# A change to a kernel

A Trainium2 kernel in raw Bass. Each change is traced through the code before it is run; then its result is given, and at the end why.

## The inputs

From the reference program:

~~~python
D_MODEL = 1024
BATCH = 1
SEQ = 1024
DEPTH = 2
CTX_LEN = 256
GRID_W = 64
D_MIX = D_MODEL
N_GROUPS = 4
GROUP_W = D_MIX // N_GROUPS
HEAD_DIM = 64
GROUP_HEADS = GROUP_W // HEAD_DIM
NORM_EPS = 1e-6
CONV_W = GROUP_W
MLA_HEADS = GROUP_HEADS
MLA_NOPE = HEAD_DIM
MLA_ROPE = HEAD_DIM // 2
MLA_QK = MLA_NOPE + MLA_ROPE
MLA_V = HEAD_DIM
MLA_W = MLA_HEADS * MLA_V
KV_RANK = D_MODEL // 8
ROPE_BASE = 10000.0
Q_BLOCK = 128
RWKV_HEADS = GROUP_HEADS
RWKV_N = HEAD_DIM
RWKV_W = GROUP_W
DECAY_LORA = 64
ICLR_LORA = 64
GATE_LORA = 128
RWKV_GN_EPS = 64e-5
RET_HEADS = GROUP_HEADS
RET_DK = HEAD_DIM
RET_DV = HEAD_DIM
RET_W = GROUP_W
RET_CHUNK = 128
RET_THETA_BASE = 10000.0
N_EXP = 16
CAP_FACTOR = 2
EXP_FF = D_MODEL
COLS_CONV = 3 * CONV_W
COLS_MLA = MLA_HEADS * MLA_QK + KV_RANK + MLA_ROPE
COLS_RWKV = 3 * RWKV_W + DECAY_LORA + ICLR_LORA + GATE_LORA
COLS_RET = 4 * RET_W
IN_COLS = COLS_CONV + COLS_MLA + COLS_RWKV + COLS_RET
~~~

The reference program's inputs, by name, type and shape:

~~~text
x: float32 [1, 1024, 1024]
c: float32 [1, 1024]
ctx: float32 [1, 256, 1024]
c_ctx: float32 [1024]
w_ada: float32 [2, 1024, 6144]
b_ada: float32 [2, 6144]
g_norm1: float32 [2, 1024]
g_norm2: float32 [2, 1024]
w_in: float32 [2, 1024, 3360]
w_out: float32 [2, 1024, 1024]
conv_w: float32 [2, 3, 256]
g_out_conv: float32 [2, 256]
g_kv_norm: float32 [2, 128]
w_uk: float32 [2, 128, 256]
w_uv: float32 [2, 128, 256]
g_q_norm: float32 [2, 96]
g_k_norm: float32 [2, 96]
g_out_mla: float32 [2, 256]
rwkv_mu: float32 [2, 1024]
rwkv_w0: float32 [2, 2, 256]
rwkv_w2: float32 [2, 2, 64, 256]
rwkv_a0: float32 [2, 2, 256]
rwkv_a2: float32 [2, 2, 64, 256]
rwkv_g2: float32 [2, 128, 256]
rwkv_k_k: float32 [2, 256]
rwkv_k_a: float32 [2, 256]
rwkv_r_k: float32 [2, 256]
g_ln_x: float32 [2, 256]
g_ret_norm: float32 [2, 256]
w_router: float32 [2, 1024, 16]
b_router: float32 [2, 16]
w_gate: float32 [2, 16, 1024, 1024]
w_up: float32 [2, 16, 1024, 1024]
w_down: float32 [2, 16, 1024, 1024]
~~~

## The kernel

This version passes the check below. Parts that the changes do not touch are left out, as marked.

~~~python
from contextlib import ExitStack
import numpy as np
import concourse.bass as bass
from concourse import mybir
ALU = mybir.AluOpType
ACT = mybir.ActivationFunctionType
F32 = mybir.dt.float32
I32 = mybir.dt.int32
U32 = mybir.dt.uint32
AX_X = mybir.AxisListType.X
P = 128
D = 1024
KT = D // P
CTX, SEQ = 256, 1024
# ... lines 15 to 21 left out
HD = 64
H = 4
# ... lines 24 to 26 left out
NE, FF = 16, 1024
CAPX, CAPC = 2 * SEQ // NE, 2 * CTX // NE
# ... lines 29 to 40 left out
    def up(self, n=1):
        self.made += n
        return self.sem, n
    def at(self, k):
        return self.sem, self.base + k
# ... lines 46 to 64 left out
def linker(eng, sig):
    def link(ins):
        ins.then_inc(*sig.up())
        eng.wait_ge(sig.sem, sig.made)
    return link
# ... lines 70 to 74 left out
    after, from_ = i[:, None] % CH > j[None, :], i[:, None] % CH >= j[None, :]
# ... lines 76 to 93 left out
    sc = HD ** -0.5
# ... lines 95 to 108 left out
    tok = np.arange(SEQ, dtype=f)
# ... lines 110 to 141 left out
        self.nc, self.g, self.I, self.blocks, self.bank, self.ring = nc, g, I, blocks, bank, ring
# ... lines 143 to 145 left out
        self.rows = self.bias
        sg = g.sg
        self.w_in, self.b_in = [sg(f"mod_in{i}") for i in range(ring)], sg("mod_bias_in")
        self.summed, self.used, self.ready, self.stored = sg("mod_mm"), sg("mod_used"), sg("mod_ready"), sg("stored")
# ... lines 150 to 161 left out
    def product(self, pe, j):
        b, k = divmod(j, MOD_LOADS)
        pe.wait_ge(*self.w_in[j % self.ring].at(16 * (j // self.ring + 1)))
        if k == 0 and b:
            pe.wait_ge(*self.used.at(b))
        for q in range(4):
            ins = self.nc.tensor.matmul(self.g.ps[32 * q:32 * q + 32, self.bank, :], self.g.cond[:, k], self.w[:, j % self.ring, q],
                                        start=(k == 0), stop=(k == KT - 1))
        ins.then_inc(*self.summed.up())
# ... lines 171 to 183 left out
    sg, ps, hT = g.sg, g.ps, g.hT
    with ExitStack() as cx:
        sb = Bufs(nc, cx, f"n{l}")
# ... lines 187 to 194 left out
        first, NW, RW = l == 0, 4, 3
# ... lines 196 to 203 left out
        tr, ev_a, ev_d, coef, chain = sg("transposed"), sg("evac_a"), sg("evac_d"), sg("coef"), sg("dve_chain")
# ... lines 205 to 348 left out
def stage_project(nc, g, I, l, M, need_ctx):
    sg, ps, hT, yT = g.sg, g.ps, g.hT, g.yT
# ... lines 351 to 368 left out
    NB, RW, RO = 6, 3, 6
# ... lines 370 to 373 left out
        sb = Bufs(nc, cx, f"p{l}")
# ... lines 375 to 380 left out
        cw, go, gm = sb("cw", [P, 3, 2]), sb("go", [P, 2]), sb("gm", [P, 2])
        w_in = [sg(f"w_slot{i}") for i in range(RW)]
        st = [sg(f"out_slot{i}") for i in range(RO)]
        mm, ev, small, chain = sg("mm_done"), [sg("evac_a"), sg("evac_d")], sg("small_in"), sg("dve_chain")
# ... lines 385 to 572 left out
    sg, ps, hT = g.sg, g.ps, g.hT
# ... lines 574 to 578 left out
        sb = Bufs(nc, cx, f"m{l}")
# ... lines 580 to 595 left out
        small, tabs_in, chain = sg("small_in"), sg("mla_tabs"), sg("dve_chain")
# ... lines 597 to 819 left out
def stage_mla_attend(nc, g, I, l, S, need_ctx):
    sg, ps, yT = g.sg, g.ps, g.yT
# ... lines 822 to 840 left out
    with ExitStack() as cx:
        sb = Bufs(nc, cx, f"a{l}")
# ... lines 843 to 849 left out
        chain, pw_in = sg("dve_chain"), sg("rw_g")
        sc, mxd, ex, tg = sg("at_sc"), sg("at_mx"), sg("at_ex"), sg("at_st")
        te_a, te_d, pv, ote = sg("evac_a"), sg("evac_d"), sg("at_pv"), sg("at_ote")
        otr, od, ytr, ye = sg("at_otr"), sg("at_od"), sg("transposed"), sg("at_ye")
# ... lines 854 to 858 left out
        with nc.Block() as block:
# ... lines 860 to 928 left out
            def _(dve):
                link = linker(dve, chain)
                for s in range(NU + 8):
# ... lines 932 to 936 left out
                    if s < NU:
                        dve.wait_ge(*sc.at(s + 1))
                        b = SB[s % 2]
                        src = ps[:, b:b + 3, :].rearrange("p b n -> p (b n)")[:, 0:units[s][2] * P]
# ... lines 941 to 950 left out
            def _(act):
                for s in range(NU + 8):
# ... lines 953 to 962 left out
                    if s < NU:
                        act.wait_ge(*mxd.at(s + 1))
                        b = SB[s % 2]
                        src = ps[:, b:b + 3, :].rearrange("p b n -> p (b n)")[:, 0:units[s][2] * P]
# ... lines 967 to 985 left out
def stage_retention(nc, g, I, l, R_rwkv, need_ctx):
    sg, ps, yT = g.sg, g.ps, g.yT
    t_first = 0 if need_ctx else NCT
    with ExitStack() as cx:
        sb = Bufs(nc, cx, f"r{l}")
# ... lines 991 to 1003 left out
        dm = sb("dm", [P, H, P])
# ... lines 1005 to 1013 left out
        z_in, small, chain = [sg(f"w_slot{i}") for i in range(2)], sg("small_in"), sg("dve_chain")
# ... lines 1015 to 1149 left out
        sg.settle(stage_over=False)
        sc, ptd, om, sqd, od, ytr, ye, sbd = (sg(n) for n in ("at_sc", "at_ex", "at_pv", "at_ote", "normed", "transposed", "evac_a", "rt_sb"))
# ... lines 1152 to 1277 left out
def bank(ps, b, w):
    return ps[:, b:b + (w + 511) // 512, :].rearrange("p b n -> p (b n)")[:, 0:w]
def stage_rwkv_prep(nc, g, I, l, R, p):
    sg, ps, M = g.sg, g.ps, R["M"]
# ... lines 1282 to 1289 left out
    NB = 2 * NT
    DBANKS, RING = ((6, 7), (3, 4)), ((0, 1), (2, 5))
    bkd, dm, cd, rm, ru, rs = ([sg(f"rw_{n}{d}") for d in range(2)] for n in ("bkd", "dmm", "cmp", "spr", "rmul", "rsub"))
# ... lines 1293 to 1295 left out
    sqd, wm, am, ssm, acted, gxd, gd, exd, chain = (sg(n) for n in ("sq_done", "rw_wm", "rw_am", "rw_ssm", "evac_a", "rw_gx",
# ... lines 1297 to 1304 left out
    with nc.Block() as block:
# ... lines 1306 to 1318 left out
        def _(pe):
            def product(b, lhsT, rhs, spans):
                for s, (t0, tw) in enumerate(spans):
                    ins = nc.tensor.matmul(ps[:, b + s, 0:tw], lhsT, rhs[:, t0:t0 + tw], start=True, stop=True)
                return ins
# ... lines 1324 to 1478 left out
def stage_rwkv_scan(nc, g, I, l, R, p, need_ctx):
    sg, ps, M, yT = g.sg, g.ps, R["M"], g.yT
# ... lines 1481 to 1485 left out
    with ExitStack() as cx:
        sb = Bufs(nc, cx, f"s{l}{p}")
# ... lines 1488 to 1495 left out
        S = [sb(f"S{d}", [P, 3, CH]) for d in DD]
# ... lines 1497 to 1501 left out
        p1, um, nl, ts, tx = sig("p1"), sig("um"), sig("nl"), sig("ts"), sig("tx")
        xm, xe, tm, wm, we, mv, mve = sig("xm"), sig("xe"), sig("tm"), sig("wm"), sig("we"), sig("mv"), sig("mve")
        umm, ue, smm, su, ye = sig("umm"), sig("ue"), sig("smm"), sig("su"), sig("ye")
        chain = sg("dve_chain")
# ... lines 1506 to 1512 left out
        def rows(d, s, a):
            return BT[0 if a == 3 else d][:, order[d][s], a]
        with nc.Block() as block:
# ... lines 1516 to 1623 left out
            def _(dve):
# ... lines 1625 to 1652 left out
                def masked(d, s):
                    dve.wait_ge(*p1[d].at(s + 1))
                    nc.vector.tensor_tensor(UM[d][:, s % 2].rearrange("p h a n -> p h (a n)"), ps[:, LV[d]:LV[d] + 2, 0:4 * CH],
                                            R["masks"][:, d].rearrange("p a n -> p (a n)").unsqueeze(1).broadcast_to([P, 2, 4 * CH]),
                                            ALU.mult).then_inc(*um[d].up())
# ... lines 1658 to 1699 left out
            def _(pool):
                for s in range(NT):
# ... lines 1702 to 1710 left out
                    for v in range(NLV):
                        for d in DD:
                            pool.wait_ge(*um[d].at(s + 1))
# ... lines 1714 to 1718 left out
            def _(act):
# ... lines 1720 to 1725 left out
                def x_out(d, s, v):
                    act.wait_ge(*xm[d].at(s * NLV + v + 1))
                    nc.scalar.copy(X[d][:].rearrange("p u n -> p (u n)"), ps[:, LV[d], 0:P]).then_inc(*xe[d].up())
                def mv_out(d, s):
                    act.wait_ge(*mv[d].at(s + 1))
                    nc.scalar.copy(MV[d][:], ps[:, LV[d] + 1, 0:P]).then_inc(*mve[d].up())
# ... lines 1732 to 1743 left out
def load_w_out(sp, g, I, l, k, done):
    sp.dma_start(g.M[:, k, 0:D], I["w_out"][l, k * P:(k + 1) * P]).then_inc(*done.up(16))
def stage_rwkv_out(nc, g, I, l, R, need_ctx):
    sg, ps, M = g.sg, g.ps, R["M"]
# ... lines 1748 to 1752 left out
    with ExitStack() as cx:
        sb = Bufs(nc, cx, f"ro{l}")
        br = sb("br", [P, 2, P])
        eps = sb("eps", [P, 1])
        mm, ycd, sqd, brd, lnd, bond, chain = (sg(n) for n in ("mm_done", "normed", "sq_done", "coef", "ln_done", "rw_g", "dve_chain"))
        w_in = sg("small_in")
        with nc.Block() as block:
            @block.sync
            def _(sp):
                for k in W_EARLY:
                    load_w_out(sp, g, I, l, k, w_in)
                sp.wait_ge(*w_in.at(16 * len(W_EARLY)))
# ... lines 1765 to 1828 left out
def stage_out(nc, g, I, l, need_ctx):
    sg, ps, yT = g.sg, g.ps, g.yT
    tiles = list(range(0 if need_ctx else NCT, NT))
    with ExitStack() as cx:
        sb = Bufs(nc, cx, f"o{l}")
        rows = sb("rows", [P, 2, 3, D])
# ... lines 1835 to 1839 left out
        h2 = sb("h2", [P, 2, D])
        hT2 = sb("hT2", [P, KT, P])
# ... lines 1842 to 1850 left out
        w_in, small, x_in, chain = sg("w_slot2"), sg("small_in"), [sg(f"w_slot{i}") for i in range(2)], sg("dve_chain")
        om, xd, sqd, hd, tr, te = sg("mm_done"), sg("coef"), sg("sq_done"), sg("normed"), sg("transposed"), sg("evac_a")
        lm, lgd, exd, afd, at, ae = sg("ro_lm"), sg("ro_lg"), sg("ro_ex"), sg("ro_aff"), sg("ro_at"), sg("ro_ae")
        xs, hs = [sg(f"out_slot{i}") for i in range(2)], [sg(f"out_slot{2 + i}") for i in range(2)]
        with nc.Block() as block:
            @block.sync
            def _(sp):
                for k in W_LATE:
                    load_w_out(sp, g, I, l, k, w_in)
                for s in range(2):
                    for n, c in enumerate((2, 3, 4)):
                        sp.dma_start(rows[:, s, n], row(g.mod[l, s, c * D:(c + 1) * D])).then_inc(*small.up(16))
# ... lines 1863 to 1879 left out
            def _(pool):
                for n, t in enumerate(tiles):
                    ts = slice(n * P, (n + 1) * P)
                    pool.wait_ge(*xd.at(n + 1))
                    pool.dma_start(g.sum_rows(l)[ts], xo[:, n % 2]).then_inc(*xs[n % 2].up(16))
                    pool.wait_ge(*g.vr.at(n + 1))
                    nc.gpsimd.tensor_tensor(st[:, 1:2], st[:, 1:2], g.mhalf[:, 0:1], ALU.pow).then_inc(*g.rq.up())
                    pool.wait_ge(*hd.at(n + 1))
                    pool.dma_start(g.h2[ts], h2[:, n % 2]).then_inc(*hs[n % 2].up(16))
# ... lines 1889 to 1891 left out
            def _(pe):
                def proj(n, ks):
# ... lines 1894 to 1896 left out
                    for i in ks:
                        k = KO[i]
                        if n == 0 and k == W_LATE[0]:
                            pe.wait_ge(*w_in.at(16 * len(W_LATE)))
# ... lines 1901 to 1905 left out
                def turned(n):
                    pe.wait_ge(*hd.at(n + 1))
# ... lines 1908 to 1919 left out
                def by_expert(n):
                    pe.wait_ge(*afd.at(n + 1))
                    nc.tensor.transpose(ps[0:NE, 7, P:2 * P], ex[:], g.ident).then_inc(*at.up())
# ... lines 1923 to 1940 left out
            def _(dve):
# ... lines 1942 to 1945 left out
                def rows_out(n):
# ... lines 1947 to 1949 left out
                    if n >= 2:
                        dve.wait_ge(*xs[n % 2].at(16 * (n // 2)))
                    link(nc.vector.tensor_tensor(xo[:, n % 2], bank(ps, 2 * (n % 2), D), rows[:, s, 0], ALU.mult))
                    nc.vector.tensor_tensor(xo[:, n % 2], xo[:, n % 2], xi_[:, n % 2], ALU.add).then_inc(*xd.up())
                def second_norm(n):
                    s = 1 if tiles[n] < NCT else 0
                    dve.wait_ge(*sqd.at(n + 1))
                    nc.vector.tensor_scalar(st[:, 1:2], st[:, 0:1], 1.0 / D, EPS, ALU.mult, ALU.add).then_inc(*g.vr.up())
                    dve.wait_ge(*g.rq.at(n + 1))
                    if n >= 2:
                        dve.wait_ge(*hs[n % 2].at(16 * (n // 2)))
                    link(nc.vector.scalar_tensor_tensor(h2[:, n % 2], xo[:, n % 2], st[:, 1:2], rows[:, s, 2], ALU.mult, ALU.mult))
                    nc.vector.tensor_tensor(h2[:, n % 2], h2[:, n % 2], rows[:, s, 1], ALU.add).then_inc(*hd.up())
                def softmax(n):
# ... lines 1964 to 1966 left out
                    nc.vector.tensor_scalar(lg[:], lg[:], st[:, 2:3], None, ALU.subtract).then_inc(*lgd.up())
# ... lines 1968 to 1988 left out
            def _(act):
                N = len(tiles)
                for n in range(N + 1):
# ... lines 1992 to 1996 left out
                    if n >= 1:
                        act.wait_ge(*lgd.at(n))
                        nc.scalar.activation(ex[:], lg[:], ACT.Exp, accum_out=st[:, 3:4]).then_inc(*exd.up())
                    if n < N:
# ... lines 2001 to 2012 stand in the diff
    NP = 64 + NE if need_ctx else 32 + NE
    A, B, C = slice(0, NE), slice(32, 32 + NE), slice(64, 64 + NE)
    t0 = float(CTX if need_ctx else 0)
    with ExitStack() as cx:
        sb = Bufs(nc, cx, f"k{l}")
# ... lines 2018 to 2024 left out
        small, found, tr, te, fl, chain = sg("small_in"), sg("normed"), sg("transposed"), sg("evac_d"), sg("coef"), sg("dve_chain")
        with nc.Block() as block:
            @block.sync
            def _(sp):
                sp.dma_start(flip[:], g.C["flip"]).then_inc(*small.up(16))
                for j in range(MOE_RW):
                    load_expert_part(sp, g, I, l, j)
            @block.vector
            def _(dve):
                link = linker(dve, chain)
# ... lines 2035 to 2050 left out
                nc.vector.tensor_tensor(g.gate[:, 0], tt[:, 0, A], ps[:, 1, 0:NE], ALU.max)
                link(nc.vector.tensor_tensor(sel[:], tt[:, 0, A], ps[:, 1, 0:NE], ALU.is_ge))
                link(nc.vector.tensor_tensor(dif[:], tt[:, 1, A], ps[:, 1, NE:2 * NE], ALU.subtract))
                link(nc.vector.tensor_tensor(dif[:], dif[:], sel[:], ALU.mult))
                link(nc.vector.tensor_tensor(dif[:], dif[:], ps[:, 1, NE:2 * NE], ALU.add))
                nc.vector.tensor_copy(g.tok[:, 0], dif[:])
                if need_ctx:
                    nc.vector.tensor_copy(g.gate[0:CAPC, 1], tt[0:CAPC, 0, C])
                    nc.vector.tensor_copy(g.tok[0:CAPC, 1], tt[0:CAPC, 1, C])
                    for q in range(4):
                        nc.vector.tensor_scalar(g.tok4[32 * q:32 * q + 32], ps[32 * q:32 * q + 32, 2, 0:NE], 4.0, float(q), ALU.mult, ALU.add)
                    nc.vector.tensor_copy(g.gate4[:], ps[:, 2, NE:2 * NE])
            @block.tensor
            def _(pe):
                pe.wait_ge(*small.at(16))
                pe.wait_ge(*found.at(1))
                nc.tensor.transpose(ps[:, 0, 0:NP], val[:], g.ident[0:NP, 0:NP])
                nc.tensor.transpose(ps[:, 0, NP:2 * NP], idf[:], g.ident[0:NP, 0:NP]).then_inc(*tr.up())
                for q in range(4 if need_ctx else 0):
                    nc.tensor.matmul(ps[32 * q:32 * q + 32, 2, 0:NE], idf[C, 0:CAPC], g.ident[C, C], start=True, stop=True)
                    nc.tensor.matmul(ps[32 * q:32 * q + 32, 2, NE:2 * NE], val[C, 0:CAPC], g.ident[C, C], start=True, stop=True)
                pe.wait_ge(*te.at(1))
                for i in range(2):
                    ins = nc.tensor.matmul(ps[:, 1, i * NE:(i + 1) * NE], flip[:], tt[:, i, B], start=True, stop=True)
                ins.then_inc(*fl.up())
        sg.settle()
# ... lines 2077 to 2109 stand in the diff
                sp.dma_start(rows[:], row(g.mod[l, 0, 5 * D:6 * D])).then_inc(*small.up(16))
                if need_ctx:
                    for q in range(4):
# ... lines 2113 to 2305 stand in the diff
def build(nc, I, C, out, dbg=None):
    g = Core()
    g.nc = nc
    kind = "Internal"
    def dram(name, shape):
        if dbg is not None and name in dbg:
            return nc.dram_tensor("out_dbg_" + name, shape, F32, kind="ExternalOutput").ap()
        return nc.dram_tensor(name, shape, F32, kind=kind).ap()
    g.mod = dram("mod_rows", [DEPTH, 2, 6 * D])
    g.x = dram("x_rows", [T, D])
    g.h2 = dram("h2_rows", [T, D])
# ... lines 2317 to 2326 left out
    with ExitStack() as ctx:
        g.sg = Signals(ctx, nc)
        fixed = Bufs(nc, ctx, "all")
        g.ps = ctx.enter_context(nc.psum_tensor("ps", [P, 8, 512], F32))
        tabs = fixed("tabs", [P, 3, P])
        g.ident, g.ones, g.blk = tabs[:, 0], tabs[:, 1], tabs[:, 2]
        g.aff = fixed("aff", [64 + NE, SEQ // 2])
        g.tok = fixed("tok", [P, 2, NE], I32)
        g.gate = fixed("gate", [P, 2, NE])
        g.tok4 = fixed("tok4", [P, NE], I32)
        g.gate4 = fixed("gate4", [P, NE])
# ... lines 2338 to 2354 left out
        for l in range(DEPTH):
            need_ctx = l < DEPTH - 1
            with ExitStack() as lay:
                g.yT = lay.enter_context(nc.sbuf_tensor(f"yT{l}", [P, KT, T], F32))
                M = g.M = lay.enter_context(nc.sbuf_tensor(f"M{l}", [P, 8, T], F32))
                with ExitStack() as mix:
# ... lines 2361 to 2377 left out
                    for p in range(2):
                        with ExitStack() as pr:
# ... lines 2380 to 2386 left out
                                ob = Bufs(nc, one, f"ro{l}{p}")
                                R["dsel"] = ob("dsel", [P, DB + 2])
                                R.update((n, ob(n, [P, 2, T])) for n in ("SG", "GX"))
                                stage_rwkv_prep(nc, g, I, l, R, p)
# ... lines 2391 to 2397 stand in the diff
        'w_uk', 'w_uv', 'g_q_norm', 'g_k_norm', 'g_out_mla', 'rwkv_mu', 'rwkv_w0', 'rwkv_w2', 'rwkv_a0', 'rwkv_a2', 'rwkv_g2',
        'rwkv_k_k', 'rwkv_k_a', 'rwkv_r_k', 'g_ln_x', 'g_ret_norm', 'w_router', 'b_router', 'w_gate', 'w_up', 'w_down']
def kernel(**inputs):
    import numpy as _np
# ... lines 2402 to 2405 left out
    arrays, I, C = {}, {}, {}
# ... lines 2407 to 2409 left out
        I[name] = nc.dram_tensor(f"in_{name}_dram", a.shape, _mybir.dt.from_np(a.dtype), kind="ExternalInput").ap()
# ... lines 2411 to 2413 left out
    out = nc.dram_tensor("out_0_dram", (1, SEQ, D), F32, kind="ExternalOutput").ap()
# ... lines 2415 to 2417 left out
~~~

## The check

Each version is built for the chip and then run in the instruction-level simulator with its race detector on. The run must end, and the outputs must be finite and agree with the reference within bounds. A version can fail by a data race, a semaphore race, a deadlock, NaN or inf, wrong values, a read of memory that it has not written, or a refusal by the build. The simulator fills memory that was never written with NaN and refuses most reads of bytes that still belong to an earlier tile.

## Change 1, to the kernel above

~~~diff
--- before.py
+++ after.py
@@ -2001,12 +2001,16 @@
                         act.wait_ge(*tr.at(n + 1))
                         nc.scalar.copy(hT2[:].rearrange("p k n -> p (k n)"), bank(ps, 4, D)).then_inc(*te.up())
         sg.settle()
-MOE_RW = 8
-MOE_PARTS = [(e, m, half) for e in range(NE) for m in range(3) for half in range(2)]
+MOE_RW = 16
+MOE_ORDER = [("g11", 0), ("u11", 0), ("g21", 0), ("u21", 0), ("g12", 0), ("u12", 0), ("g22", 0), ("u22", 0),
+             ("d0", -1), ("d1", -1), ("d2", -1), ("d3", -1)]
+MOE_PARTS = [(name, e + d) for e in range(NE + 1) for name, d in MOE_ORDER if 0 <= e + d < NE]
+PART_AT = {part: j for j, part in enumerate(MOE_PARTS)}
 def load_expert_part(sp, g, I, l, j):
-    e, m, half = MOE_PARTS[j]
-    src = I[("w_gate", "w_up", "w_down")[m]][l, e].rearrange("(k p) f -> p k f", p=P)[:, 4 * half:4 * half + 4]
-    sp.dma_start(g.moe_w[:, j % MOE_RW], src).then_inc(*g.sg(f"w_slot{j % MOE_RW}").up(16))
+    name, e = MOE_PARTS[j]
+    half, c = divmod(int(name[1]), 2) if name[0] == "d" else (int(name[1]) - 1, int(name[2]) - 1)
+    src = I[{"g": "w_gate", "u": "w_up", "d": "w_down"}[name[0]]][l, e].rearrange("(k p) f -> p k f", p=P)
+    sp.dma_start(g.moe_w[:, j % MOE_RW], src[:, 4 * half:4 * half + 4, 512 * c:512 * c + 512]).then_inc(*g.sg(f"w_slot{j % MOE_RW}").up(16))
 def stage_topk(nc, g, I, l, need_ctx):
     sg, ps = g.sg, g.ps
     HALF = SEQ // 2
@@ -2077,33 +2081,53 @@
 def stage_moe(nc, g, I, l, need_ctx):
     sg, ps = g.sg, g.ps
     RW, w = MOE_RW, g.moe_w
-    XB = 2 if need_ctx else 4
+    A_, B_, C_, D_, CB, CD, YB = 0, 1, 2, 3, 4, 5, 6
+    P1, P2, P6, P5, P7, P4, P3 = range(1, 8)
+    S1, S2, S3, S4 = range(4)
+    C11, C22, C21, C12 = range(1, 5)
+    HF = P // 2
     with ExitStack() as cx:
         sb = Bufs(nc, cx, f"e{l}")
-        xe = sb("xe", [P, 3, D])
-        xT = sb("xT", [P, KT, P])
+        xe = sb("xe", [P, 2, D])
+        xT = sb("xT", [P, 2, KT, P])
+        xs = sb("xs", [P, 4, 4, HF])
+        t2 = sb("t2", [P, 2, 4, 512])
+        part = sb("part", [P, 2, 512])
+        cb = sb("cb", [P, 2, 2, 512])
         hid = sb("hid", [P, FF])
         hT2 = sb("hT2", [P, KT, P])
-        ye = sb("ye", [P, 2, D])
+        ye = sb("ye", [P, D])
         rows = sb("rows", [P, D])
         small = sg("small_in")
         w_in = [sg(f"w_slot{i}") for i in range(RW)]
-        ga, sc = [sg(f"moe_gather{b}") for b in range(3)], sg("moe_scatter")
-        gm, um, dm = sg("moe_gm"), sg("moe_um"), sg("moe_dm")
-        xtr, xte, xtd, si, hd, htr, hte, htd, yd = (sg(n) for n in ("moe_xtr", "moe_xte", "moe_xtd", "moe_silu", "moe_hid", "moe_htr", "moe_hte",
-                                                                    "moe_htd", "moe_ye"))
+        ga, sc = [sg(f"moe_gather{b}") for b in range(2)], sg("moe_scatter")
+        pm, td, xsd, tcd, cd = sg("moe_pm"), sg("moe_wsum"), sg("moe_xsum"), sg("moe_part"), sg("moe_join")
+        xtr, xte, hs, hd, htr, he, dm, yd = (sg(n) for n in ("moe_xtr", "moe_xte", "moe_silu", "moe_hid", "moe_htr", "moe_hte", "moe_dm", "moe_ye"))
+        chain, achain = sg("dve_chain"), sg("moe_achain")
         if need_ctx:
-            xc = sb("xc", [CAPC, 3, D])
+            xc = sb("xc", [CAPC, D])
             xTc = sb("xTc", [P, KT, CAPC])
             gu = sb("gu", [P, 512])
-            gs = sb("gs", [P, 4, 2, CAPC])
             hTc = sb("hTc", [P, 4, 2, CAPC])
-            yc = sb("yc", [P, 2, 256])
+            yc = sb("yc", [P, 256])
             rowc = sb("rowc", [P, 256])
-            gac, scc = [sg(f"moe_cgather{b}") for b in range(3)], sg("moe_cscatter")
+            gac, scc = sg("moe_cgather0"), sg("moe_cscatter")
             cgu, cev, ctr, cgs, chd, dmc, ydc = (sg(n) for n in ("moe_cgu", "moe_cev", "moe_ctr", "moe_cgs", "moe_chd", "moe_cdm", "moe_cye"))
             xtrc, xtec = sg("moe_cxtr"), sg("moe_cxte")
         dst = g.sum_rows(l)
+        def quarter(name, e):
+            return w[:, PART_AT[name, e] % RW]
+        def quarter_in(eng, name, e):
+            j = PART_AT[name, e]
+            eng.wait_ge(*w_in[j % RW].at(16 * (j // RW)))
+        def product_at(e, p):
+            return pm.at(7 * e + p)
+        def joined_at(e, c):
+            return cd.at(4 * e + c)
+        def tokens(e, k, r):
+            return xT[:, e % 2, 4 * k:4 * k + 4, r * HF:(r + 1) * HF]
+        def out_of(c):
+            return cb[:, {C11: 0, C12: 0, C21: 1, C22: 1}[c], {C11: 0, C21: 0, C12: 1, C22: 1}[c]]
         with nc.Block() as block:
             @block.sync
             def _(sp):
@@ -2113,193 +2137,318 @@
                         sp.dma_start(rowc[32 * q:32 * q + 32], g.mod[l, 1, 5 * D + 256 * q:5 * D + 256 * q + 256].partition_broadcast(32)) \
                             .then_inc(*small.up(16))
                 for j in range(RW, len(MOE_PARTS)):
-                    eo, mo, half = MOE_PARTS[j - RW]
-                    if mo < 2 and need_ctx:
-                        sp.wait_ge(*cgu.at(eo + 1))
-                    elif mo == 0:
-                        sp.wait_ge(*gm.at(2 * eo + half + 1))
-                    elif mo == 1:
-                        sp.wait_ge(*um.at(2 * eo + 2))
-                    elif need_ctx:
-                        sp.wait_ge(*dmc.at(eo + 1))
+                    name, eo = MOE_PARTS[j - RW]
+                    if name[0] == "d":
+                        if need_ctx:
+                            sp.wait_ge(*dmc.at(eo + 1))
+                        else:
+                            sp.wait_ge(*dm.at(4 * eo + int(name[1]) + 1))
                     else:
-                        sp.wait_ge(*dm.at(2 * eo + half + 1))
+                        sp.wait_ge(*product_at(eo, {"11": P5, "12": P7, "21": P4, "22": P3}[name[1:]]))
                     load_expert_part(sp, g, I, l, j)
             @block.gpsimd
             def _(pool):
                 def gather(e):
-                    if e >= 3:
-                        pool.wait_ge(*xtr.at(e - 2))
-                    pool.indirect_dma_start(xe[:, e % 3], None, g.h2, bass.IndirectOffsetOnAxis(ap=g.tok[:, 0, e:e + 1], axis=0)) \
-                        .then_inc(*ga[e % 3].up(16))
-                    if need_ctx:
-                        if e >= 3:
-                            pool.wait_ge(*xtrc.at(e - 2))
-                        pool.indirect_dma_start(xc[:, e % 3], None, g.h2, bass.IndirectOffsetOnAxis(ap=g.tok[0:CAPC, 1, e:e + 1], axis=0)) \
-                            .then_inc(*gac[e % 3].up(16))
+                    if e >= 2:
+                        pool.wait_ge(*xtr.at(2 * (e - 2) + 2))
+                    pool.indirect_dma_start(xe[:, e % 2], None, g.h2, bass.IndirectOffsetOnAxis(ap=g.tok[:, 0, e:e + 1], axis=0)) \
+                        .then_inc(*ga[e % 2].up(16))
+                def gather_context(e):
+                    if e >= 1:
+                        pool.wait_ge(*xtrc.at(e))
+                    pool.indirect_dma_start(xc[:], None, g.h2, bass.IndirectOffsetOnAxis(ap=g.tok[0:CAPC, 1, e:e + 1], axis=0)) \
+                        .then_inc(*gac.up(16))
                 gather(0)
+                if need_ctx:
+                    gather_context(0)
                 gather(1)
+                if need_ctx:
+                    gather_context(1)
                 for e in range(NE):
                     if e + 2 < NE:
                         gather(e + 2)
+                        if need_ctx:
+                            gather_context(e + 2)
                     pool.wait_ge(*yd.at(e + 1))
                     if e:
                         pool.wait_ge(*sc.at(16 * e))
-                    pool.indirect_dma_start(dst, bass.IndirectOffsetOnAxis(ap=g.tok[:, 0, e:e + 1], axis=0), ye[:, e % 2], None,
+                    pool.indirect_dma_start(dst, bass.IndirectOffsetOnAxis(ap=g.tok[:, 0, e:e + 1], axis=0), ye[:], None,
                                             compute_op=ALU.add).then_inc(*sc.up(16))
                     if need_ctx:
                         pool.wait_ge(*ydc.at(e + 1))
                         if e:
                             pool.wait_ge(*scc.at(16 * e))
                         pool.indirect_dma_start(dst.rearrange("t (q f) -> (t q) f", q=4), bass.IndirectOffsetOnAxis(ap=g.tok4[:, e:e + 1], axis=0),
-                                                yc[:, e % 2], None, compute_op=ALU.add).then_inc(*scc.up(16))
+                                                yc[:], None, compute_op=ALU.add).then_inc(*scc.up(16))
                 pool.wait_ge(*sc.at(16 * NE))
                 if need_ctx:
                     pool.wait_ge(*scc.at(16 * NE))
             @block.tensor
             def _(pe):
-                def part(e, m, half):
-                    j = 6 * e + 2 * m + half
-                    pe.wait_ge(*w_in[j % RW].at(16 * (j // RW)))
-                    return w[:, j % RW]
-                def x_transposes(e):
-                    pe.wait_ge(*ga[e % 3].at(16 * (e // 3 + 1)))
-                    for k in range(KT):
-                        ins = nc.tensor.transpose(ps[:, XB + k // 4, (k % 4) * P:(k % 4 + 1) * P], xe[:, e % 3, k * P:(k + 1) * P], g.ident)
+                def x_transposes(e, half):
+                    if half == 0:
+                        pe.wait_ge(*ga[e % 2].at(16 * (e // 2 + 1)))
+                        if e >= 2:
+                            pe.wait_ge(*he.at(2 * (e - 2) + 1))
+                    else:
+                        pe.wait_ge(*xte.at(2 * e + 1))
+                    for k in range(4):
+                        ins = nc.tensor.transpose(ps[:, C_, k * P:(k + 1) * P], xe[:, e % 2, (4 * half + k) * P:(4 * half + k + 1) * P], g.ident)
                     ins.then_inc(*xtr.up())
                 def c_transposes(e):
-                    pe.wait_ge(*gac[e % 3].at(16 * (e // 3 + 1)))
+                    pe.wait_ge(*gac.at(16 * (e + 1)))
+                    if e:
+                        pe.wait_ge(*xtec.at(e))
                     for k in range(KT):
-                        ins = nc.tensor.transpose(ps[:, 4, k * CAPC:(k + 1) * CAPC], xc[:, e % 3, k * P:(k + 1) * P], g.ident[0:CAPC, 0:CAPC])
+                        ins = nc.tensor.transpose(ps[:, CD, 256 + k * CAPC:256 + (k + 1) * CAPC], xc[:, k * P:(k + 1) * P], g.ident[0:CAPC, 0:CAPC])
                     ins.then_inc(*xtrc.up())
-                x_transposes(0)
+                def product(b, x, weights, first):
+                    for k in range(4):
+                        for q in range(2):
+                            ins = nc.tensor.matmul(ps[HF * q:HF * q + HF, b, :], x[:, k], weights[q][:, k], start=(first and k == 0), stop=(k == 3),
+                                                   skip_group_check=True)
+                    ins.then_inc(*pm.up())
+                def raw(e, name):
+                    for m in "gu":
+                        quarter_in(pe, m + name, e)
+                    return [quarter(m + name, e) for m in "gu"]
+                def summed(e, name):
+                    return [quarter(m + name, e) for m in "gu"]
+                def first_products(e):
+                    pe.wait_ge(*xte.at(2 * e + 1))
+                    if e:
+                        pe.wait_ge(*tcd.at(3 * e))
+                    product(A_, tokens(e, 0, 0), raw(e, "11"), True)
+                    pe.wait_ge(*xte.at(2 * e + 2))
+                    if e:
+                        pe.wait_ge(*joined_at(e - 1, C11))
+                    product(B_, tokens(e, 1, 0), raw(e, "21"), True)
+                def context_products(e):
+                    pe.wait_ge(*xtec.at(e + 1))
+                    if e:
+                        pe.wait_ge(*chd.at(e))
+                    for half in range(2):
+                        parts = [raw(e, f"{half + 1}1"), raw(e, f"{half + 1}2")]
+                        for k in range(4):
+                            for q in range(4):
+                                ins = nc.tensor.matmul(ps[32 * q:32 * q + 32, CB, :], xTc[:, 4 * half + k], parts[q % 2][q // 2][:, k],
+                                                       start=(half == 0 and k == 0), stop=(half == 1 and k == 3))
+                    ins.then_inc(*cgu.up())
+                def context_turned(e):
+                    pe.wait_ge(*cev.at(e + 1))
+                    for i in range(4):
+                        ins = nc.tensor.transpose(ps[:, CB, i * P:(i + 1) * P], gu[:, i * P:(i + 1) * P], g.ident)
+                    ins.then_inc(*ctr.up())
+                def other_products(e):
+                    more = e + 1 < NE
+                    pe.wait_ge(*tcd.at(3 * e + 1))
+                    pe.wait_ge(*xsd.at(4 * e + S2 + 1))
+                    pe.wait_ge(*td.at(8 * e + 4))
+                    product(A_, xs[:, S2], [t2[:, 0], t2[:, 1]], False)
+                    if more:
+                        x_transposes(e + 1, 0)
+                    if e:
+                        pe.wait_ge(*he.at(2 * e))
+                    product(D_, xs[:, S1], summed(e, "11"), True)
+                    if more:
+                        x_transposes(e + 1, 1)
+                        if need_ctx:
+                            c_transposes(e + 1)
+                    pe.wait_ge(*tcd.at(3 * e + 2))
+                    pe.wait_ge(*xsd.at(4 * e + S3 + 1))
+                    pe.wait_ge(*td.at(8 * e + 6))
+                    product(A_, xs[:, S3], summed(e, "12"), False)
+                    if more:
+                        pe.wait_ge(*xte.at(2 * e + 4))
+                    pe.wait_ge(*td.at(8 * e + 8))
+                    product(C_, tokens(e, 1, 1), summed(e, "21"), True)
+                    pe.wait_ge(*joined_at(e, C22))
+                    pe.wait_ge(*xsd.at(4 * e + S4 + 1))
+                    product(D_, xs[:, S4], summed(e, "22"), False)
+                x_transposes(0, 0)
+                x_transposes(0, 1)
                 if need_ctx:
                     c_transposes(0)
+                first_products(0)
+                if need_ctx:
+                    context_products(0)
+                    context_turned(0)
                 for e in range(NE):
-                    pe.wait_ge(*xte.at(e + 1))
-                    pe.wait_ge(*xtd.at(e + 1))
-                    for half in range(2):
-                        wp = part(e, 0, half)
-                        for c in range(2):
-                            for k in range(4):
-                                ins = nc.tensor.matmul(ps[:, c, :], xT[:, 4 * half + k], wp[:, k, c * 512:(c + 1) * 512],
-                                                       start=(half == 0 and k == 0), stop=(half == 1 and k == 3))
-                        ins.then_inc(*gm.up())
-                    for c in range(2):
-                        for half in range(2):
-                            wp = part(e, 1, half)
-                            for k in range(4):
-                                ins = nc.tensor.matmul(ps[:, 2 + c, :], xT[:, 4 * half + k], wp[:, k, c * 512:(c + 1) * 512],
-                                                       start=(half == 0 and k == 0), stop=(half == 1 and k == 3))
-                        ins.then_inc(*um.up())
-                    if need_ctx:
-                        pe.wait_ge(*xtec.at(e + 1))
-                        for half in range(2):
-                            wg, wu = part(e, 0, half), part(e, 1, half)
-                            for k in range(4):
-                                for q in range(4):
-                                    ins = nc.tensor.matmul(ps[32 * q:32 * q + 32, 4, :], xTc[:, 4 * half + k],
-                                                           (wg, wu)[q // 2][:, k, (q % 2) * 512:(q % 2 + 1) * 512],
-                                                           start=(half == 0 and k == 0), stop=(half == 1 and k == 3))
-                        ins.then_inc(*cgu.up())
-                    elif e + 1 < NE:
-                        x_transposes(e + 1)
+                    other_products(e)
+                    if e + 1 < NE:
+                        first_products(e + 1)
+                        if need_ctx:
+                            context_products(e + 1)
                     for k in range(KT):
                         if k % 4 == 0:
                             pe.wait_ge(*hd.at(2 * e + 1 + k // 4))
-                        ins = nc.tensor.transpose(ps[:, k // 4, (k % 4) * P:(k % 4 + 1) * P], hid[:, k * P:(k + 1) * P], g.ident)
+                        ins = nc.tensor.transpose(ps[:, C_ + k // 4, (k % 4) * P:(k % 4 + 1) * P], hid[:, k * P:(k + 1) * P], g.ident)
                         if k % 4 == 3:
                             ins.then_inc(*htr.up())
-                    if need_ctx and e + 1 < NE:
-                        x_transposes(e + 1)
                     if e:
                         pe.wait_ge(*yd.at(e))
                     for half in range(2):
-                        wp = part(e, 2, half)
-                        pe.wait_ge(*(htd if half else hte).at(e + 1))
+                        pe.wait_ge(*he.at(2 * e + half + 1))
                         for c in range(2):
+                            name = f"d{2 * half + c}"
+                            quarter_in(pe, name, e)
                             for k in range(4):
-                                ins = nc.tensor.matmul(ps[:, 6 + c, :], hT2[:, 4 * half + k], wp[:, k, c * 512:(c + 1) * 512],
+                                ins = nc.tensor.matmul(ps[:, YB + c, :], hT2[:, 4 * half + k], quarter(name, e)[:, k],
                                                        start=(half == 0 and k == 0), stop=(half == 1 and k == 3))
-                        ins.then_inc(*dm.up())
+                            ins.then_inc(*dm.up())
                     if need_ctx:
-                        pe.wait_ge(*cev.at(e + 1))
+                        pe.wait_ge(*chd.at(e + 1))
                         if e:
                             pe.wait_ge(*ydc.at(e))
-                        for i in range(4):
-                            ins = nc.tensor.transpose(ps[:, 5, i * P:(i + 1) * P], gu[:, i * P:(i + 1) * P], g.ident)
-                        ins.then_inc(*ctr.up())
-                        if e + 1 < NE:
-                            c_transposes(e + 1)
-                        pe.wait_ge(*chd.at(e + 1))
                         for half in range(2):
-                            wp = part(e, 2, half)
                             for i in range(4):
                                 for q in range(4):
-                                    ins = nc.tensor.matmul(ps[32 * q:32 * q + 32, 5, 0:256], hTc[:, i, half], wp[:, i, 256 * q:256 * q + 256],
+                                    ins = nc.tensor.matmul(ps[32 * q:32 * q + 32, CD, 0:256], hTc[:, i, half],
+                                                           quarter(f"d{2 * half + q // 2}", e)[:, i, 256 * (q % 2):256 * (q % 2) + 256],
                                                            start=(half == 0 and i == 0), stop=(half == 1 and i == 3))
                         ins.then_inc(*dmc.up())
+                        if e + 1 < NE:
+                            context_turned(e + 1)
             @block.scalar
             def _(act):
-                def x_copy(e):
-                    act.wait_ge(*xtr.at(e + 1))
-                    nc.scalar.copy(xT[:, 0:4].rearrange("p k n -> p (k n)"), ps[:, XB]).then_inc(*xte.up())
+                link = linker(act, achain)
+                def x_copy(e, half):
+                    act.wait_ge(*xtr.at(2 * e + half + 1))
+                    nc.scalar.copy(xT[:, e % 2, 4 * half:4 * half + 4].rearrange("p k n -> p (k n)"), ps[:, C_]).then_inc(*xte.up())
                 def c_copy(e):
                     act.wait_ge(*xtrc.at(e + 1))
-                    nc.scalar.copy(xTc[:].rearrange("p k n -> p (k n)"), ps[:, 4, 0:KT * CAPC]).then_inc(*xtec.up())
-                x_copy(0)
+                    nc.scalar.copy(xTc[:].rearrange("p k n -> p (k n)"), ps[:, CD, 256:256 + KT * CAPC]).then_inc(*xtec.up())
+                def partial(e, p, i):
+                    act.wait_ge(*product_at(e, p))
+                    if p == P1 and e:
+                        act.wait_ge(*joined_at(e - 1, C21))
+                    if p == P6 and e:
+                        act.wait_ge(*joined_at(e - 1, C12))
+                    if p == P7:
+                        act.wait_ge(*joined_at(e, C11))
+                    nc.scalar.copy(part[:, i], ps[:, A_]).then_inc(*tcd.up())
+                def gate(e, c):
+                    act.wait_ge(*joined_at(e, c))
+                    r, n = (0, 0) if c == C11 else (0, 1) if c == C12 else (1, 0) if c == C21 else (1, 1)
+                    return nc.scalar.activation(hid[HF * r:HF * r + HF, 512 * n:512 * n + 512], out_of(c)[0:HF], ACT.Silu)
+                def context_copy(e):
+                    act.wait_ge(*cgu.at(e + 1))
+                    nc.scalar.copy(gu[:], ps[:, CB]).then_inc(*cev.up())
+                def context_gate(e):
+                    act.wait_ge(*ctr.at(e + 1))
+                    if e:
+                        act.wait_ge(*dmc.at(e))
+                    nc.scalar.activation(hTc[:], ps[:, CB].rearrange("p (i q n) -> p i q n", i=4, q=4)[:, :, 0:2], ACT.Silu).then_inc(*cgs.up())
+                x_copy(0, 0)
+                x_copy(0, 1)
                 if need_ctx:
                     c_copy(0)
+                partial(0, P1, 0)
+                if need_ctx:
+                    context_copy(0)
+                    context_gate(0)
                 for e in range(NE):
-                    act.wait_ge(*gm.at(2 * e + 2))
-                    for c in range(2):
-                        nc.scalar.activation(hid[:, c * 512:(c + 1) * 512], ps[:, c], ACT.Silu).then_inc(*si.up())
-                    if need_ctx:
-                        act.wait_ge(*cgu.at(e + 1))
-                        nc.scalar.copy(gu[:], ps[:, 4]).then_inc(*cev.up())
-                    elif e + 1 < NE:
-                        x_copy(e + 1)
-                    act.wait_ge(*htr.at(2 * e + 1))
-                    nc.scalar.copy(hT2[:, 0:4].rearrange("p k n -> p (k n)"), ps[:, 0]).then_inc(*hte.up())
-                    if need_ctx:
-                        if e + 1 < NE:
-                            x_copy(e + 1)
-                        act.wait_ge(*ctr.at(e + 1))
-                        nc.scalar.activation(gs[:], ps[:, 5].rearrange("p (i q n) -> p i q n", i=4, q=4)[:, :, 0:2], ACT.Silu).then_inc(*cgs.up())
-                        if e + 1 < NE:
+                    more = e + 1 < NE
+                    partial(e, P6, 1)
+                    if more:
+                        x_copy(e + 1, 0)
+                        x_copy(e + 1, 1)
+                        if need_ctx:
                             c_copy(e + 1)
+                    partial(e, P7, 0)
+                    gate(e, C11)
+                    link(gate(e, C22))
+                    link(gate(e, C21))
+                    nc.scalar.copy(out_of(C21)[0:HF], out_of(C11)[HF:P]).then_inc(*hs.up())
+                    gate(e, C12)
+                    nc.scalar.copy(out_of(C22)[0:HF], out_of(C12)[HF:P]).then_inc(*hs.up())
+                    if more:
+                        partial(e + 1, P1, 0)
+                        if need_ctx:
+                            context_copy(e + 1)
+                    for half in range(2):
+                        act.wait_ge(*htr.at(2 * e + half + 1))
+                        nc.scalar.copy(hT2[:, 4 * half:4 * half + 4].rearrange("p k n -> p (k n)"), ps[:, C_ + half]).then_inc(*he.up())
+                    if more and need_ctx:
+                        context_gate(e + 1)
             @block.vector
             def _(dve):
-                def x_copy(e):
-                    dve.wait_ge(*xtr.at(e + 1))
-                    nc.vector.tensor_copy(xT[:, 4:8].rearrange("p k n -> p (k n)"), ps[:, XB + 1]).then_inc(*xtd.up())
-                x_copy(0)
+                def token_sums(e):
+                    dve.wait_ge(*xte.at(2 * e + 2))
+                    if e:
+                        dve.wait_ge(*product_at(e - 1, P3))
+                    for i, (a, b, op) in enumerate(((tokens(e, 0, 1), tokens(e, 1, 1), ALU.add),
+                                                    (xs[:, S1], tokens(e, 0, 0), ALU.subtract),
+                                                    (tokens(e, 0, 0), tokens(e, 0, 1), ALU.subtract),
+                                                    (tokens(e, 1, 0), xs[:, S2], ALU.subtract))):
+                        if i in (S2, S4):
+                            dve.wait_ge(*xsd.at(4 * e + i))
+                        nc.vector.tensor_tensor(xs[:, i], a, b, op).then_inc(*xsd.up())
+                def weight_sums(e, i):
+                    if i == 0:
+                        dve.wait_ge(*product_at(e, P2))
+                        if need_ctx:
+                            dve.wait_ge(*cgu.at(e + 1))
+                    for q, m in enumerate("gu"):
+                        b11, b12, b21, b22 = (quarter(m + n, e) for n in ("11", "12", "21", "22"))
+                        if i == 0:
+                            quarter_in(dve, m + "12", e)
+                        if i == 1:
+                            quarter_in(dve, m + "22", e)
+                        if i in (1, 3):
+                            dve.wait_ge(*td.at(8 * e + 2 * (i - 1 if i == 1 else 1) + q + 1))
+                        if i == 3:
+                            dve.wait_ge(*td.at(8 * e + 3 + q))
+                        to, a, b = ((b11, b12, b11), (t2[:, q], b22, b11), (b12, b22, b12), (b21, t2[:, q], b21))[i]
+                        nc.vector.tensor_tensor(to, a, b, ALU.subtract).then_inc(*td.up())
+                def joined(e, c):
+                    dve.wait_ge(*product_at(e, {C11: P2, C22: P5, C21: P4, C12: P3}[c]))
+                    dve.wait_ge(*tcd.at(3 * e + {C11: 1, C12: 2, C21: 3, C22: 3}[c]))
+                    b = {C11: B_, C22: D_, C21: C_, C12: D_}[c]
+                    nc.vector.tensor_tensor(out_of(c), part[:, 1 if c == C12 else 0], ps[:, b],
+                                            ALU.subtract if c == C21 else ALU.add).then_inc(*cd.up())
+                def hidden(e, n):
+                    dve.wait_ge(*hs.at(2 * e + n + 1))
+                    h = slice(512 * n, 512 * n + 512)
+                    nc.vector.tensor_tensor(hid[:, h], hid[:, h], cb[:, 1, n], ALU.mult).then_inc(*hd.up())
+                def context_hidden(e):
+                    dve.wait_ge(*cgs.at(e + 1))
+                    nc.vector.tensor_tensor(hTc[:], hTc[:], ps[:, CB].rearrange("p (i q n) -> p i q n", i=4, q=4)[:, :, 2:4], ALU.mult) \
+                        .then_inc(*chd.up())
+                token_sums(0)
+                for i in range(4):
+                    weight_sums(0, i)
+                if need_ctx:
+                    context_hidden(0)
+                joined(0, C11)
                 dve.wait_ge(*small.at(80 if need_ctx else 16))
                 for e in range(NE):
-                    for c in range(2):
-                        dve.wait_ge(*um.at(2 * e + c + 1))
-                        dve.wait_ge(*si.at(2 * e + c + 1))
-                        h = slice(c * 512, (c + 1) * 512)
-                        nc.vector.tensor_tensor(hid[:, h], hid[:, h], ps[:, 2 + c], ALU.mult).then_inc(*hd.up())
-                    if not need_ctx and e + 1 < NE:
-                        x_copy(e + 1)
-                    dve.wait_ge(*htr.at(2 * e + 2))
-                    nc.vector.tensor_copy(hT2[:, 4:8].rearrange("p k n -> p (k n)"), ps[:, 1]).then_inc(*htd.up())
-                    if need_ctx and e + 1 < NE:
-                        x_copy(e + 1)
-                    dve.wait_ge(*dm.at(2 * e + 2))
-                    if e >= 2:
-                        dve.wait_ge(*sc.at(16 * (e - 1)))
-                    nc.vector.scalar_tensor_tensor(ye[:, e % 2], bank(ps, 6, D), g.gate[:, 0, e:e + 1], rows[:], ALU.mult, ALU.mult).then_inc(*yd.up())
+                    more = e + 1 < NE
+                    joined(e, C22)
+                    joined(e, C21)
+                    hidden(e, 0)
+                    joined(e, C12)
+                    hidden(e, 1)
+                    if more:
+                        token_sums(e + 1)
+                        for i in range(3):
+                            weight_sums(e + 1, i)
+                    dve.wait_ge(*dm.at(4 * e + 4))
+                    if e:
+                        dve.wait_ge(*sc.at(16 * e))
+                    nc.vector.scalar_tensor_tensor(ye[:], bank(ps, YB, D), g.gate[:, 0, e:e + 1], rows[:], ALU.mult, ALU.mult).then_inc(*yd.up())
+                    if more:
+                        weight_sums(e + 1, 3)
                     if need_ctx:
-                        dve.wait_ge(*cgs.at(e + 1))
-                        nc.vector.tensor_tensor(hTc[:], gs[:], ps[:, 5].rearrange("p (i q n) -> p i q n", i=4, q=4)[:, :, 2:4], ALU.mult) \
-                            .then_inc(*chd.up())
                         dve.wait_ge(*dmc.at(e + 1))
-                        if e >= 2:
-                            dve.wait_ge(*scc.at(16 * (e - 1)))
-                        nc.vector.scalar_tensor_tensor(yc[:, e % 2], ps[:, 5, 0:256], g.gate4[:, e:e + 1], rowc[:], ALU.mult, ALU.mult) \
+                        if e:
+                            dve.wait_ge(*scc.at(16 * e))
+                        nc.vector.scalar_tensor_tensor(yc[:], ps[:, CD, 0:256], g.gate4[:, e:e + 1], rowc[:], ALU.mult, ALU.mult) \
                             .then_inc(*ydc.up())
+                        if more:
+                            context_hidden(e + 1)
+                    if more:
+                        joined(e + 1, C11)
         sg.settle()
 class Core:
     pass
@@ -2391,7 +2540,7 @@
                             stage_rwkv_scan(nc, g, I, l, R, p, need_ctx)
                     stage_rwkv_out(nc, g, I, l, R, need_ctx)
                 stage_out(nc, g, I, l, need_ctx)
-            with nc.sbuf_tensor(f"moe_w{l}", [P, MOE_RW, 4, 1024], F32) as g.moe_w:
+            with nc.sbuf_tensor(f"moe_w{l}", [P, MOE_RW, 4, 512], F32) as g.moe_w:
                 stage_topk(nc, g, I, l, need_ctx)
                 stage_moe(nc, g, I, l, need_ctx)
 _INS = ['x', 'c', 'ctx', 'c_ctx', 'w_ada', 'b_ada', 'g_norm1', 'g_norm2', 'w_in', 'w_out', 'conv_w', 'g_out_conv', 'g_kv_norm',
~~~

### Trace

1. Diff, in order.
- `MOE_RW` goes from 8 to 16. A part becomes a quarter `[P,4,512]`, loaded in `MOE_ORDER` on `w_slot0..15`.
- SBUF: `xe`, `xc`, `ye`, `yc` lose buffers. `xs`, `t2`, `part`, `cb` are new, `xT` doubles, `gs` goes.
- PSUM: A_ to D_ are banks 0 to 3, CB is 4, CD is 5, YB is 6 and 7.
- SP waits on `product_at`, `dm` or `dmc`. The pool gathers over two `xe` slots and one `xc`.
- PE runs seven products per expert. ACT copies partials and gates. DVE forms sums, joins and the output.
- `moe_w` is `[P,16,4,512]`.

2. Algebra. `xs` holds S1=A21+A22, S2=S1-A11, S3=A11-A21, S4=A12-S2. Weights: T1=B12-B11 (into b11), T2=B22-T1 (`t2`), T3=B22-B12 (b12), T4=T2-B21 (b21). A_ holds P1, then P1+P6, then also P7. D_ holds P5, then P5+P3. The joins give C11=P1+P2, C22=(P1+P6+P7)+P5, C21=(P1+P6+P7)-P4, C12=(P1+P6)+P5+P3. These are the Winograd formulas; fp32 sums add only rounding.

3. Accumulation bits. `start=(first and k == 0)` clears the bits of quadrants 0-1 for q=0 and 2-3 for q=1. Does anything clear A_ between P1 and P7, or D_ between P5 and P3? Transposes in that span go to C_, CD and CB. P6, P7 and P3 therefore accumulate, as meant.

4. Counts. PE issues P1,P2,P6,P5,P7,P4,P3, matching `range(1, 8)`. DVE joins C11,C22,C21,C12, matching 1 to 4. `tcd` per expert is 3e+1, +2, +3. `td` is 8e+1..8: i=1 waits 8e+1+q and i=3 waits 8e+3+q, the T1 and T2 of the same q. `xsd` waits 4e+1 before S2 and 4e+3 before S4.

5. Weight ring. j=0..7 are expert 0, 8..15 expert 1, 16..19 d0..d3 of 0, 20..27 expert 2. j=16 takes slot 0 after P5(0), the last reader of g11; `td.at(8e+4)` puts DVE's T2 read before that. j=18 waits P4(0), j=20 waits P7(0), j=24 waits P5(1), j=32 waits `dmc.at(1)` (or `dm.at(1)`). Last trip: d0(15) replaces g12(15) and waits P7(15). Each wait is on work earlier in PE's order than the load's consumer. For j=16 `at(16*1)` is counted over a base that already holds the top-k load. No cycle and no shared in-flight increment.

6. Raw weights overwritten in place: can DVE destroy b11, b12 or b21 while the context products need them? `weight_sums(e, 0)` waits `product_at(e, P2)` and `cgu.at(e + 1)`, covering P1, P2 and the context. DVE waits for 12 and 22 by `quarter_in`. In layer 1 PE gets 22 through `td`. Covered.

7. SBUF reuse. `x_copy(e+1)` overwrites the xT slot of e-1; ACT has already passed `joined_at(e-1, C21)`, after P4(e-1), and token sums precede it. part[0] waits C21(e-1) or C11(e); part[1] waits C12(e-1). `t2` is rewritten after P2(e), behind P6(e-1). `ye` and `yc` wait `sc.at(16*e)` and `scc.at(16*e)`. `xTc` is rewritten after `cgu`, `gu` after `ctr`, `hTc` after `dmc`. Each overwrite is held.

8. Hidden rows. C21's gate goes from partitions 0-63 to 64-127 of `hid`, then `out_of(C21)[0:HF]` takes C11's up half; `link(gate(e, C21))` finishes the read first. For n=1, C22's gate was linked earlier. `hidden` thus multiplies 128 matching rows. The unlinked C11 and C12 gates precede their `hs` copies on ACT, whose queue is strict FIFO. Start partitions 0 and 64 serve 64 rows, and each DVE pair of SBUF inputs starts in one quadrant.

9. Banks A_ to D_. P1(e) waits tcd 3e; P2(e) waits C11(e-1). `x_transposes(e+1,0)` waits the C_ copy of e-1; for expert 1, PE has passed xte 2. P4 waits xte 2e+4. P5 waits he 2e. Hidden transposes wait hd, after C21 and C12. YB waits yd(e). CB waits chd, then cev. These are ordered by bank.

10. Bank CD. PE writes columns 256:512 in `c_transposes(e+1)`; DVE reads `ps[:, CD, 0:256]` for `yc` of e-1. What orders them at e=1? PE has incremented dmc to 1, then passes cev 2, tcd 4, xsd 6, td 12, `ga[0]` 32, he 1, he 2, xte 5, gac 48 and xtec 2. td 12 comes from `weight_sums(1,1)`, ahead of yc(0) on DVE. `ga[0]` 32 and gac 48 are issued in pool trip 0 before its `ydc.at(1)`. None follows yc(0). The columns are disjoint, so no byte is contested, but the bank and quadrants are shared. The Trainium skill's PSUM notes call a same-bank access by two engines in one cycle a collision even at disjoint columns.

11. How close in time? After dmc, PE runs four transposes, P6, four transposes, P5 and four more transposes, with an ACT copy between. DVE needs one 256-column read, perhaps behind a scatter of e-2 that is long issued. An actual same-cycle meeting looks unlikely, though no line forbids it. In the other direction the context down products follow `xtec.at(e+2)`, so `c_copy` is finished.

12. Deadlock, middle trip. DVE's `weight_sums(e+1,0)` needs P2(e+1) and cgu(e+2); PE needs chd(e+1), C11(e) and xtec(e+2), all earlier. `gather_context(e+2)` needs xtrc e+2, from `other_products(e)`. ACT's P7 needs C11(e), joined before. At e=15 `more` is false and every `e+1` wait drops out. It drains.

13. Space in layer 0: moe_w 131072 bytes; xe 8192, xT 8192, xs 4096, t2 16384, part 4096, cb 8192, hid, hT2, ye and rows 16384 together, 65536 in all. Context: 4096+1024+2048+1024+1024+1024=10240. Sum 206848. Printed fixed tiles: 1536+2048+128+128+64+64=3968, giving 210816 against about 212,800. The remaining bytes, about 2,000, must hold the fixed tiles of omitted lines 2338 to 2354, which cannot be totalled.

14. Weighing. Bytes, counts and values close. Two risks remain: the CD bank sharing of step 10, possible only on unusual timing unless the detector demands an order by bank, and the thin margin of step 13. The riskiest new access is the in-place weight difference, closed by `dve.wait_ge(*cgu.at(e + 1))` and P2. A pass is the likelier forecast, with a bank-conflict report as the first alternative.

Verdict before the run: it passes the check (chance of passing: 64 in 100).

### Result

The version failed with a data race.

~~~text
PsumBankConflict: PSUM bank conflict (core 0): PE WRITE(ps) and the earlier DVE READ(ps) both use PSUM bank 5, partitions 0-31, and nothing orders them: the earlier instruction is DVE instruction #1445 and engine PE is only synchronized with DVE instructions through #1439.
Prior Instruction I-17807 : DVE TensorScalarPtr wait:S[signal34]>=129 out=[dt.float32@e0_yc_set:[[256, 128], [1, 256]]] in=[dt.float32@ps_set+2560:[[4096, 128], [1, 256]], dt.float32@all_gate4_set:[[16, 128], [1, 1]], dt.float32@e0_rowc_set:[[256, 128], [1, 256]]] op0=AluOpType.mult reverse0=False op1=AluOpType.mult reverse1=False apply_transpose=False is_tensor_scalar_addr=False is_scalar_tensor_tensor=True is_tensor_tensor_scan=False negate_second_output=False  update:S[signal33]++1
Current Instruction I-14129 :  PE Matmult wait:S[signal31]>=188 out=[dt.float32@ps_set+2816:[[4096, 128], [1, 32]]] in=[dt.float32@all_tabs_set:[[384, 32], [1, 32]], dt.float32@e0_xc_set:[[1024, 32], [1, 128]]] start_tensor_calc=True stop_tensor_calc=True is_transpose=True tile_size=(32, 128) tile_position=(0, 0) 
~~~

## Trying a fix

Step 10 found it: PE's transpose of `e0_xc_set` at `ps_set+2816` writes bank 5 while DVE #1445, the `e0_yc_set` read at `ps_set+2560`, is unordered; PE knows DVE only through #1439. `c_transposes(e)` must wait for `yc` of expert e-2, `ydc.at(e - 1)`.

~~~diff
--- before.py
+++ after.py
@@ -2200,4 +2200,6 @@
                     if e:
                         pe.wait_ge(*xtec.at(e))
+                    if e >= 2:
+                        pe.wait_ge(*ydc.at(e - 1))
                     for k in range(KT):
                         ins = nc.tensor.transpose(ps[:, CD, 256 + k * CAPC:256 + (k + 1) * CAPC], xc[:, k * P:(k + 1) * P], g.ident[0:CAPC, 0:CAPC])
~~~

The wait puts the bank 5 read before the transposes, and through `xtrc` before ACT's `c_copy` too. A cycle is the new risk: `yc` of e-2 needs `dmc.at(e - 1)`, the earlier weight sums and the scatter of e-3, all fed by PE work before `c_transposes(e)`. No space or count changes. The other banks are ordered by their waits; a fault hidden behind this one, perhaps in layer 1, stays possible but less likely. Chance of passing: 86 in 100.

The patched version passed the check.

The run confirms the order cures the fault: no other bank conflict or deadlock showed, and both layers passed. The single wait was tested alone, though not on a chip. It gives up the overlap of `yc` of expert e-2 with `c_transposes(e)`; since PE issues in order, P7, P4 and P3 of expert e-1 stand behind the same wait. No part of the change is undone, and no other printed place needs mending.

## Why change 1 failed

The rule that decides the case is in the message (bank and partitions) and in the Trainium skill's PSUM page: two engines in one bank and quadrant collide even at disjoint columns. Before the change, `xc` was transposed into bank 4, and `ydc.at(e)` stood ahead of PE's next write to bank 5, where `yc` is read. On a chip a same-cycle meeting raises an error and can corrupt the read. Nothing excludes it; how often it would occur is not run.

The trace in hindsight. Step 10 found the exact pair and correctly showed that nothing orders it. Step 11 then set it aside: "An actual same-cycle meeting looks unlikely". Step 14 kept a pass "unless the detector demands an order by bank". The check does demand it, so the missing order decided the case; timing did not. Step 11 also counts too little work on DVE with "DVE needs one 256-column read". PE's last word from DVE is `td` 12, instruction #1439. The two differences of `weight_sums(1, 2)`, the `ye` product of expert 0 and the two differences of `weight_sums(1, 3)` may all still stand before the `yc` read, #1445.

Step 5 is also wrong on the last trip. `d0` of expert 15 is j=188, and 188-16=172 is `d0` of expert 13, so the wait is `dmc.at(14)` (`dm.at(53)` in layer 1), not P7. It is still safe.

Step 3 lists the transposes between P1 and P7 as going "to C_, CD and CB". The hidden transposes of expert e stand between P1(e+1) and P6(e+1) and write `ps[:, C_ + k // 4`, so they also reach `D_`. None of them touches `A_`, and none stands between P5 and P3, so the conclusion of the step holds.

The space doubt of step 13 did not stop the build.

To carry over. When a change packs two uses into one PSUM bank, list every engine pair on that bank and quadrant and require a semaphore path between them, whatever the columns. A missing path is the finding; an estimate of timing does not close it.
